# A change to a kernel

A Trainium2 kernel in raw Bass. Each change is traced through the code before it is run; then its result is given, and at the end why.

## The inputs

From the reference program:

~~~python
D_MODEL = 1024
BATCH = 1
SEQ = 1024
DEPTH = 2
DEC_BATCH = 8
DEC_SEQ = 4
PAST_LEN = 256
PAGE_SIZE = 128
N_A_LAYERS = DEPTH // 2
N_B_LAYERS = DEPTH - N_A_LAYERS
D_RNN = D_MODEL
N_LRU_BLOCKS = 8
LRU_BLOCK = D_RNN // N_LRU_BLOCKS
LRU_C = 8.0
CONV_A_WIDTH = 4
N_HEADS = 16
HEAD_DIM = D_MODEL // N_HEADS
D_FF = 3 * D_MODEL
CONV_F_WIDTH = 3
Q_BLOCK = 128
FORGET_BIAS_OFFSET = 3.0
RMS_EPS = 1e-6
kernel_name = "yoco_hawk_fox_convffn_step"
~~~

The reference program's inputs, by name, type and shape:

~~~text
x_prompt: float32 [1, 1024, 1024]
x_sample: float32 [8, 4, 1024]
cache_k: float32 [20, 128, 16, 64]
cache_v: float32 [20, 128, 16, 64]
cache_logf: float32 [20, 128, 16]
state_lru_h: float32 [1, 8, 1024]
state_lru_conv: float32 [1, 8, 3, 1024]
state_ffn_conv: float32 [2, 8, 2, 3072]
page_table: int32 [8, 2]
norm_a_g: float32 [1, 1024]
w_a_in: float32 [1, 1024, 2048]
conv_a_w: float32 [1, 4, 1024]
conv_a_b: float32 [1, 1024]
w_a_gate: float32 [1, 8, 128, 256]
b_a_gate: float32 [1, 8, 256]
lru_lambda: float32 [1, 1024]
w_a_out: float32 [1, 1024, 1024]
norm_f_g: float32 [2, 1024]
w_f_in: float32 [2, 1024, 6144]
conv_f_w: float32 [2, 3, 3072]
conv_f_b: float32 [2, 3072]
w_f_out: float32 [2, 3072, 1024]
norm_kv_g: float32 [1024]
w_kv: float32 [1024, 2064]
b_forget: float32 [16]
norm_b_g: float32 [1, 1024]
w_q: float32 [1, 1024, 1024]
w_o: float32 [1, 1024, 1024]
norm_out_g: float32 [1024]
~~~

## The kernel

This version passes the check below. Parts that the changes do not touch are left out, as marked.

~~~python
from contextlib import ExitStack
import numpy as np
import concourse.bass as bass
from concourse import mybir
F32 = mybir.dt.float32
F32R = mybir.dt.float32r
BF16 = mybir.dt.bfloat16
I32 = mybir.dt.int32
ALU = mybir.AluOpType
ACT = mybir.ActivationFunctionType
P = 128
D = 1024
KT = D // P
# ... lines 14 to 16 left out
T = SEQ + NS
# ... lines 18 to 20 left out
NHP = NH // 2
# ... lines 22 to 25 left out
FSTEPS = DF // P // FT
FJ = 2 * FT + KT
NQB = SEQ // P
# ... lines 29 to 35 left out
UNITS = 1 + 2 * NQB
# ... lines 37 to 41 left out
J_FG = J_F0 + FSTEPS * FJ
J_QKV = J_FG + 1
J_O = J_QKV + 3 * NHP
EARLY = 5
HK = KT // 2
J_LATE = J_O + EARLY
J_F1 = J_LATE + KT
J_END = J_F1 + FSTEPS * FJ
BLOCKS = [7, 6, 1, 0, 5, 4, 3, 2]
UNIT_OF = [None] + [(h, i) for h in range(2) for i in BLOCKS]
HI_SLOTS = [1, 6, 13]
LO_SLOTS = [2, 7, 14]
# ... lines 54 to 62 stand in the diff
def hybrid_step_kernel(nc, ins, outs):
    ctx = ExitStack()
    with ctx:
        base = (nc.sbuf_base + 31) // 32 * 32
        end = [base]
        def at(name, shape, dt, offset):
            return nc.alloc_sbuf_tensor_at(name, shape, dt, offset=offset)
        def region(floats):
            o = end[0]
# ... lines 72 to 74 left out
        def sem(name):
            return ctx.enter_context(nc.semaphore(name))
        o_x7 = end[0] + 4 * (KT - 1) * T
        X = at("X", [P, KT, T], F32, region(KT * T))
        o_x = region(2 * KT * T)
        end_x = o_x + 8 * KT * T
        XH = at("XH", [P, KT, T], F32R, o_x)
        XL = at("XL", [P, KT, T], F32R, o_x + 4 * KT * T)
# ... lines 83 to 150 left out
        YO = at("YO", [P, HK, 2, T], F32R, o_y)
        VV = at("VV", [P, NQB, 4, HD], F32R, o); o += 8 * SEQ
        SB = at("SB", [P, 2, SEQ], F32, o); o += 8 * SEQ
        o_p = o
        PTH = [at("PTH", [P, NQB, 2, P], F32R, o_p), at("PTH_odd", [P, NQB // 2, 2, P], F32R, o_u)]
        PTL = [at("PTL", [P, NQB, 2, P], F32R, o_p + 8 * SEQ),
               at("PTL_odd", [P, NQB // 2, 2, P], F32R, o_u + 4 * SEQ)]
# ... lines 158 to 181 left out
        nmax = at("nmax", [P, UNITS], F32, o_t)
        lsum = at("lsum", [P, UNITS], F32, o_t + 4 * 32)
        linv = at("linv", [P, UNITS], F32, o_t + 4 * 64)
# ... lines 185 to 196 left out
        def yo(k, part):
            return XL[:, 2 * k + part, :] if k < HK else YO[:, YO_HOME[k], part, :]
        def residual(d):
            return RES[:, d, :]
        def o_weights(J):
            if J < J_LATE:
                return ins["wo"][KT - EARLY + J - J_O][:, 0:HK * P]
            if J < J_LATE + KT - EARLY:
                return ins["wo"][J - J_LATE]
            return ins["wo"][J - J_LATE][:, HK * P:KT * P]
# ... lines 207 to 217 left out
        def bias_of(c, v):
            if v == 0:
                return DM
            if v <= NQB:
                return NF
            return NF_last if c == NHP - 1 else WR[:, (J_QKV + 3 * c + 5) % 2, :]
        def dec_home(c):
            return X[0:2 * NS, c if c > NHP - 4 else KT - 2, 0:P]
        def out_double(d, hp):
            h, i = UNIT_OF[2 * d + 2]
            return X[HALF[h], hp, P * i:P * (i + 2)]
        gain_ld, ones_ld, const_ld, gw_ld = sem("gain_ld"), sem("ones_ld"), sem("const_ld"), sem("gw_ld")
        x_ld = [sem(f"x_ld{n}") for n in range(KT)]
        raw_ld = [sem("raw_ld0"), sem("raw_ld1")]
        w_gained, w_hi, w_ready = sem("w_gained"), sem("w_hi"), sem("w_ready")
        job_done, acc_read = sem("job_done"), sem("acc_read")
# ... lines 234 to 253 left out
        nf_ld, nf_odd, sel_ld, mask_ready = sem("nf_ld"), sem("nf_odd"), sem("sel_ld"), sem("mask_ready")
        logits_seen, probs_seen = sem("logits_seen"), sem("probs_seen")
        cc_ld = [sem(f"cc_ld{b}") for b in range(DB)]
        q_hi, q_lo, k_hi, k_lo, qd_done = sem("q_hi"), sem("q_lo"), sem("k_hi"), sem("k_lo"), sem("qd_done")
        v_t, v_hi, v_lo, vn_rd = sem("v_t"), sem("v_hi"), sem("v_lo"), sem("vn_rd")
        qk_done, s_read, e_done, rl_done = sem("qk_done"), sem("s_read"), sem("e_done"), sem("rl_done")
        p_norm, t_done, pt_hi, pt_lo = sem("p_norm"), sem("t_done"), sem("pt_hi"), sem("pt_lo")
        ptx_zero, zero_seen, dec_out, dec_t = sem("ptx_zero"), sem("zero_seen"), sem("dec_out"), sem("dec_t")
# ... lines 262 to 268 stand in the diff
        def wait(eng, s, v):
            if not isinstance(v, int) or v > 0:
                eng.wait_ge(s, v)
        def wait_apart(eng, s, v, seen):
            eng.wait_ge(s, v)
            if not isinstance(v, int):
                eng.sem_inc(seen, 1)
        def fixed(first, per, step):
            return (first + per * step, 0, 0) if isinstance(step, int) else (first, per, step)
        def shape_of(J):
            for f in (J_F0, J_F1):
                if f <= J < f + FSTEPS * FJ:
                    return (KT * P if (J - f) % FJ < 2 * FT else FT * P), False
            if J == J_FG:
                return KT * NH, True
            if J_O <= J < J_F1 and not J_LATE <= J < J_LATE + KT - EARLY:
                return HK * P, False
            return KT * P, J_QKV <= J < J_O
        def load_weights(sp, src, first, per=0, step=0):
            first, per, step = fixed(first, per, step)
            J, par, (n, _) = first + per * step, first % 2, shape_of(first)
            wait(sp, w_ready, J - 1)
            sp.dma_start(WR[:, par, 0:n], src).then_inc(raw_ld[par], 16)
        def gate_raw():
            return WR[:, J_FG % 2, 0:KT * NH].rearrange("p (k m) -> p k m", m=NH)
        def gate_rows(lo):
            w = WH[:, J_FG % 2, 0:KT * (GLO + NH)].rearrange("p (k m) -> p k m", m=GLO + NH)
            return w[:, :, lo:lo + NH]
        def hi_weights(act, first, per=0, step=0):
            first, per, step = fixed(first, per, step)
            if first >= J_END:
                return
            J, par, (n, gained) = first + per * step, first % 2, shape_of(first)
            if gained:
                act.wait_ge(w_gained, J - J_FG + 1)
            else:
                act.wait_ge(raw_ld[par], 16 * (first // 2 + 1 + per // 2 * step))
            wait(act, job_done, J - 1)
            if first == J_FG:
                nc.scalar.activation(gate_rows(0), gate_raw(), ACT.Copy).then_inc(w_hi, 1)
                return
            nc.scalar.activation(WH[:, par, 0:n], WR[:, par, 0:n], ACT.Copy).then_inc(w_hi, 1)
        def lo_weights(dve, first, per=0, step=0):
            first, per, step = fixed(first, per, step)
            if first >= J_END:
                return
            J, par, (n, _) = first + per * step, first % 2, shape_of(first)
            dve.wait_ge(w_hi, J + 1)
            if first == J_FG:
                nc.vector.tensor_tensor(gate_rows(GLO), gate_raw(), gate_rows(0).bitcast(F32),
                                        ALU.subtract).then_inc(w_ready, 1)
                return
            nc.vector.tensor_tensor(WL[:, par, 0:n], WR[:, par, 0:n], WH[:, par, 0:n].bitcast(F32),
                                    ALU.subtract).then_inc(w_ready, 1)
# ... lines 323 to 331 left out
        def job(pe, first, per, step, xh, xl, nk=KT, before_k=None, after_k=None, m=P, freed=None):
            J, par = first + per * step, first % 2
            pe.wait_ge(w_ready, J + 1)
            wait(pe, acc_read, J - 1)
            for k in range(nk):
# ... lines 337 to 339 left out
                if k == nk - 1:
                    mm.then_inc(job_done, 1)
# ... lines 342 to 347 left out
        def split_hi(act, p, d, ready, value, gain=None, split=True):
            act.wait_ge(ready, value)
            if split and gain is None:
                nc.scalar.activation(XH[:, d, :], X[:, d, :], ACT.Copy).then_inc(x_hi, 1)
            elif split:
                nc.scalar.activation(XH[:, d, :], X[:, d, :], ACT.Identity,
# ... lines 354 to 356 left out
            nc.scalar.activation(square_to(d), X[:, d, :], ACT.Square).then_inc(sq_done, 1)
        def split_lo(dve, p, d, gain=None):
            dve.wait_ge(x_hi, KT * p + d + 1)
            if gain is None:
                ins_ = nc.vector.tensor_tensor(XL[:, d, :], X[:, d, :], XH[:, d, :].bitcast(F32), ALU.subtract)
            else:
                ins_ = nc.vector.scalar_tensor_tensor(XL[:, d, :], X[:, d, :], gains[:, gain, d:d + 1],
                                                      XH[:, d, :].bitcast(F32), ALU.mult, ALU.subtract)
            ins_.then_inc(x_lo, 1)
        def add_square(pool, p, d):
# ... lines 367 to 369 left out
            nc.gpsimd.tensor_tensor(RS[:, :], RS[:, :], square_to(d), ALU.add).then_inc(sq_sum, 1)
# ... lines 371 to 409 left out
        def _(sp):
            for n in range(KT):
                sp.dma_start(X[:, n, :], ins["xT"][n]).then_inc(x_ld[n], 16)
                if n == 0:
                    sp.dma_start(gains[:, :, :], ins["gains"]).then_inc(gain_ld, 16)
                if n < 2:
                    load_weights(sp, ins["wa"][n], n)
# ... lines 417 to 424 left out
            for J in range(2, J_AOUT + 3):
                load_weights(sp, ins["wa"][J], J)
            for n in range(KT):
                sp.wait_ge(y_lo, n + 1)
                sp.dma_start(X[:, n, :], ins["xT"][n]).then_inc(x_ld[n], 16)
                if n >= 3:
                    load_weights(sp, ins["wa"][J_AOUT + n], J_AOUT + n)
# ... lines 432 to 437 left out
            def ffn(L, step):
                first, fs = (J_F0, J_F1)[L], L * FSTEPS + step
# ... lines 440 to 442 left out
                for j in range(2 * FT):
                    load_weights(sp, ins["wfi"][L, step, j], first + j, FJ, step)
                for d in range(KT):
                    load_weights(sp, ins["wfo"][L, step, d], first + 2 * FT + d, FJ, step)
                    if d == 1:
                        sp.wait_ge(f_rows, 2 * FT * (fs + 1))
                        sp.dma_start(outs["ffn_p"][L, step], fop[:, :, :]).then_inc(f_out, 16)
                        sp.dma_start(outs["ffn_s"][L, step], fos[:, :, :, :]).then_inc(f_out, 16)
            ffn(0, 0)
            for step in range(1, FSTEPS - 1):
                ffn(0, step)
# ... lines 454 to 460 stand in the diff
                              (maskF, "mask")):
                sp.dma_start(dst[:, :], ins[name]).then_inc(b_const, 16)
            load_weights(sp, ins["wqkv"][0, 2], J_QKV + 2)
            sp.wait_ge(const_ld, 64)
            page = [sp.value_load(ptab[0:1, j:j + 1], min_val=0, max_val=ins["clf"].shape[0] - 1)
                    for j in range(DB * NPG)]
            for b in range(DB):
                for g in range(NPG):
# ... lines 469 to 482 left out
            load_weights(sp, ins["wqkv"][1, 0], J_QKV + 3)
            sp.wait_ge(acc_read, J_QKV + 2)
# ... lines 485 to 493 left out
            def pair(c, t):
                hp, u0, last = c + 2 * t, UNITS * c + 2 * UNITS * t, c == NHP - 1
                if c == 0:
                    keys_twice(0, 0, 0)
                sp.wait_ge(acc_read, J_QKV + 3 * c + 3 + 6 * t)
                sp.dma_start(outs["v"][hp], VS[:, :]).then_inc(v_out, 16)
                wait(sp, s_read, u0)
                if c == 0:
                    sp.dma_start(NF[:, :], ins["nf"][0, :].partition_broadcast(P)).then_inc(nf_ld, 16)
                if not last:
                    load_weights(sp, ins["wqkv"][hp + 1, 1], J_QKV + 3 * c + 4, 6, t)
                else:
# ... lines 506 to 511 stand in the diff
                    sp.wait_ge(pv_done, PVS * c + 1 + 2 * PVS * t)
                    load_cache("ck", hp + 1)
                keys_twice(c, t, 1)
                if last:
                    sp.wait_ge(k_out, 16 * NHP)
                else:
                    sp.wait_ge(w_ready, J_QKV + 3 * c + 6 + 6 * t)
                sp.dma_start(bias_of(c, 1 + NQB)[:, 0:SEQ],
                             ins["nf"][2 * hp + 1, :].partition_broadcast(P)).then_inc(nf_odd, 16)
                if not last:
                    sp.wait_ge(s_read, u0 + 1 + NQB)
                    sp.dma_start(NF[:, :], ins["nf"][2 * hp + 2, :].partition_broadcast(P)).then_inc(nf_ld, 16)
                if c == NHP - 2:
                    load_weights(sp, o_weights(J_O), J_O)
                elif not last:
                    load_weights(sp, ins["wqkv"][hp + 2, 0], J_QKV + 3 * c + 6, 6, t)
                if not last:
                    sp.wait_ge(acc_read, J_QKV + 3 * c + 5 + 6 * t)
# ... lines 530 to 536 stand in the diff
            for step in range(1, FSTEPS - 1):
                ffn(1, step)
            ffn(1, FSTEPS - 1)
            for c, (a, b) in enumerate(YCHUNKS):
                for d in range(0, KT, 2):
                    sp.wait_ge(yo_done, KT * c + d + 2)
                    sp.dma_start(outs["y"][d:d + 2, :, a:b].rearrange("d p t -> p d t"),
                                 X[:, d:d + 2, a:b]).then_inc(y_out, 16)
            sp.wait_ge(y_out, 16 * len(YCHUNKS) * KT // 2)
# ... lines 546 to 550 left out
        def _(pool):
# ... lines 552 to 561 left out
            for n in range(KT):
                pool.wait_ge(acc_read, rec_job(n) + 1)
# ... lines 564 to 570 left out
            pool.wait_ge(job_done, J_F0)
# ... lines 572 to 579 left out
            for d in range(1, KT):
                if d >= KT - 2:
                    gain(J_FG + d - (KT - 2))
# ... lines 583 to 590 left out
            gain(J_QKV + 3)
            def pair(c, t):
                if c == 0:
                    pool.wait_ge(df_mm, 1)
                else:
                    wait_apart(pool, pv_done, PVS * c - 1 + 2 * PVS * t, zero_seen)
                for g in range(NPG):
                    nc.gpsimd.memset(PTX[g], 0.0).then_inc(ptx_zero, 1)
                for r in (4, 5, 6):
# ... lines 600 to 609 stand in the diff
        @block.scalar
        def _(act):
            act.wait_ge(a_pad, 1)
            nc.scalar.activation(rcol[:, 9:10], rcol[:, 10:11], ACT.Sqrt).then_inc(root_ready, 1)
            act.wait_ge(gain_ld, 16)
            for d in range(KT):
                act.wait_ge(x_ld[d], 16)
                nc.scalar.activation(YH[:, d, :], X[:, d, :], ACT.Identity,
                                     scale=gains[:, 0, d:d + 1]).then_inc(x_hi, 1)
                nc.scalar.activation(SQ[d], X[:, d, :], ACT.Square).then_inc(sq_done, 1)
                if d < 2:
                    hi_weights(act, d)
# ... lines 622 to 655 left out
            def coefficients(n, weights=None):
# ... lines 657 to 659 left out
                if weights is not None:
                    hi_weights(act, weights)
# ... lines 662 to 665 left out
            def branch(n):
                act.wait_ge(acc_read, branch_job(n) + 1)
# ... lines 668 to 670 left out
            def y_split_hi(n):
                if n < KT - 1:
                    act.wait_ge(x_free, n + 1)
                else:
                    act.wait_ge(job_done, J_AOUT)
                act.wait_ge(y_done, 2 * (n + 1))
                nc.scalar.activation(YH[:, n, :], X[:, n, :], ACT.Copy).then_inc(y_hi, 1)
            hi_weights(act, 2)
            hi_weights(act, 3)
# ... lines 680 to 684 left out
            hi_weights(act, branch_job(0) + 2)
            gate_sigmoids(1)
            hi_weights(act, rec_job(2) + 2)
            coefficients(0)
            branch(0)
            for n in range(1, KT - 1):
# ... lines 691 to 693 left out
                if n > 1:
                    hi_weights(act, rec_job(n + 1) + 2)
# ... lines 696 to 708 left out
            hi_weights(act, J_AOUT + 1)
# ... lines 710 to 712 left out
            for d in range(KT):
                hi_weights(act, J_AOUT + d + 2)
                split_hi(act, 1, d, acc_read, J_AOUT + d + 1, gain=1)
# ... lines 716 to 719 left out
            def ffn(L, step, last):
                first = (J_F0, J_F1)[L]
                act.wait_ge(f_par, 32 * (L * FSTEPS + step + 1))
                conv_rows(0)
                for j in range(FJ):
                    f = j // 2
                    F = L * FSTEPS * FT + f + FT * step
                    hi_weights(act, first + j + 2, FJ, step)
# ... lines 728 to 742 left out
                    elif last and j < FJ - 1 + (L == 0):
# ... lines 744 to 746 left out
                        split_hi(act, 2 + 2 * L, d, acc_read, first + j + 1 + FJ * step, split=(L == 0))
            def ffn_layer(L):
                act.wait_ge(job_done, (J_F0, J_F1)[L])
# ... lines 750 to 755 left out
            hi_weights(act, J_FG + 2)
# ... lines 757 to 760 left out
            hi_weights(act, J_FG + 3)
            hi_weights(act, J_FG + 4)
            def queries_hi(c, t, h):
                act.wait_ge(acc_read, J_QKV + 3 * c + 1 + 6 * t)
                if c > 0:
                    act.wait_ge(qk_done, UNITS * (c - 1) + 1 + (h + 1) * NQB + 2 * UNITS * t)
                nc.scalar.activation(QHL[h][HALF[h], :], QS[HALF[h], 0:SEQ], ACT.Copy).then_inc(q_hi, 1)
            def keys_hi(c, t, h):
                act.wait_ge(acc_read, J_QKV + 3 * c + 2 + 6 * t)
                if c > 0:
                    act.wait_ge(qk_done, UNITS * (c - 1) + 1 + (h + 1) * NQB + 2 * UNITS * t)
# ... lines 772 to 781 left out
            def pair(c, t):
                hp, u0 = c + 2 * t, UNITS * c + 2 * UNITS * t
                def jq(r):
                    return J_QKV + 3 * c + r, 6, t
                if c == 0:
                    queries_hi(0, 0, 0)
                    keys_hi(0, 0, 0)
                for v in range(UNITS + 3):
                    if v == 1:
# ... lines 791 to 798 stand in the diff
                        act.wait_ge(s_read, UNITS * NHP)
                        act.wait_ge(k_out, 16 * NHP)
                        o_split_hi(6)
                        hi_weights(act, J_LATE + 1)
                    if v == Q_SLOT and c < NHP - 1:
                        queries_hi(c + 1, t, 0)
                    if v == K_SLOT and c < NHP - 1:
                        keys_hi(c + 1, t, 0)
                    if v < UNITS:
# ... lines 808 to 830 left out
                    elif 2 <= v <= UNITS:
# ... lines 832 to 836 left out
                        act.wait_ge(pv_done, PVS * c + 1 + 2 * PVS * t)
                        nc.scalar.activation(dec_home(c), O_ps[0:2 * NS, 0:P], ACT.Copy).then_inc(dec_out, 1)
                    if v == 3:
                        act.wait_ge(dec_t, c + 1 + 2 * t)
                        for h in range(2):
                            o_d = O_ps[HALF[h], P:P + 2 * NS].rearrange("p (b h j) -> p b h j", h=2, j=DS)
                            last_ = nc.scalar.activation(X[HALF[h], hp, SEQ:T].rearrange("p (b j) -> p b j", j=DS),
                                                         o_d[:, :, h, :], ACT.Copy)
# ... lines 845 to 865 stand in the diff
            act.wait_ge(o_half, PVS * NHP)
            act.wait_ge(o_read, NQB * NHP)
            o_split_hi(KT - 1)
            for d in range(KT):
                hi_weights(act, J_LATE + d + 2)
                split_hi(act, 3, d, acc_read, J_LATE + d + 1, gain=4)
            root(act, 3)
            ffn_layer(1)
# ... lines 874 to 883 left out
            for c, (a, b) in enumerate(YCHUNKS):
                act.wait_ge(y_evicted, c + 1)
                act.wait_ge(sq_sum, 7 * 3 + 5)
                nc.scalar.activation(U[:, 1, a:b], X[:, KT - 1, a:b], ACT.Square).then_inc(y_squared, 1)
# ... lines 888 to 892 left out
        def _(pe):
# ... lines 894 to 924 left out
            k_step(KT - 1, 0, 0, YH, YL, KT).then_inc(job_done, 1)
# ... lines 926 to 933 left out
            k_step(KT - 1, 1, 1, YH, YL, KT).then_inc(job_done, 1)
            for J in range(2, J_AOUT):
                n = J // 2 - 1 if J == 2 else (J - 1) // 2
                last = J == J_AOUT - 1
# ... lines 938 to 941 left out
                job(pe, J, 0, 0, YH, YL, after_k=between, freed=x_free if last else None)
            for J in (J_AOUT, J_AOUT + 1):
                pe.wait_ge(w_ready, J + 1)
                pe.wait_ge(acc_read, J - 1)
# ... lines 946 to 950 left out
            for J in (J_AOUT, J_AOUT + 1):
                k_step(KT - 1, J % 2, J % 2, YH, YL, KT).then_inc(job_done, 1)
            for J in range(J_AOUT + 2, J_F0):
                job(pe, J, 0, 0, YH, YL)
            def ffn(L, step, head=False, tail=False):
                first = (J_F0, J_F1)[L]
                for j in range(2 * FT):
                    job(pe, first + j, FJ, step, XH, XL,
# ... lines 959 to 970 left out
            pe.wait_ge(w_ready, J_FG + 1)
            pe.wait_ge(acc_read, J_FG - 1)
            for k in range(KT):
                stream_ready(2)(k)
                w = WH[:, J_FG % 2, k * (GLO + NH):(k + 1) * (GLO + NH)]
                for y, part in ((XH, 0), (XL, 1)):
                    for ch in range(3):
                        mm = nc.tensor.matmul(psum[0:GLO + NH, ch, 0:CH], w, y[:, k, ch * CH:(ch + 1) * CH],
                                              start=(k == 0 and part == 0), stop=(k == KT - 1 and part == 1),
                                              skip_group_check=True)
            mm.then_inc(job_done, 1)
            mean_square(pe, 2)
            job(pe, J_QKV, 0, 0, XH, XL)
            job(pe, J_QKV + 1, 0, 0, XH, XL)
# ... lines 985 to 987 left out
            def decay_rows(k):
                if k != KT - 2:
                    return
                pe.wait_ge(acc_read, J_QKV + 2)
# ... lines 992 to 999 left out
            job(pe, J_QKV + 2, 0, 0, XH, XL, before_k=decay_rows)
            def pair(c, t):
                u0, last = UNITS * c + 2 * UNITS * t, c == NHP - 1
                steps = [(n, k) for n in range(3 * EARLY if last else len(CHUNKS)) for k in range(HK if last else KT)]
                def bank_free(n):
                    if n < 2:
                        pe.wait_ge(acc_read, J_QKV + 3 * (c + 1) + 6 * t)
                    elif n % 3 == 1:
                        pe.wait_ge(acc_read, J_QKV + 3 * (c + 1) + n // 3 + 6 * t)
                    else:
                        pe.wait_ge(qkv_rd, 6 * c + 2 * ((n - 2) // 3) + (n - 2) % 3 + 1 + 12 * t)
                def project():
                    n, k = steps.pop(0)
                    r, ch = (n // 3, n % 3) if last else CHUNKS[n]
                    nk = HK if last else KT
# ... lines 1015 to 1021 left out
                    if last and n == 0:
                        pe.wait_ge(o_lo, k + 1)
                    yh, yl = (yo(k, 0), yo(k, 1)) if last else (XH[:, k, :], XL[:, k, :])
                    for w, y, part in ((wh, yh, 0), (wh, yl, 1), (wl, yh, 2)):
                        mm = nc.tensor.matmul(A_ps[(c + n) % 2], w, y[:, ch * CH:(ch + 1) * CH],
                                              start=(k == 0 and part == 0), stop=(k == nk - 1 and part == 2),
                                              skip_group_check=True)
                    if k == nk - 1:
                        mm.then_inc(job_done if n % 3 == 2 else qkv_mm, 1)
                def values():
                    pe.wait_ge(acc_read, J_QKV + 3 * c + 3 + 6 * t)
                    wait(pe, pt_lo, (UNITS - 1) * (c + 2 * t))
                    for kb in range(NQB):
# ... lines 1035 to 1038 left out
                    wait(pe, o_read, NQB * c + 2 * NQB * t)
                    nc.tensor.transpose(O_ps[0:NS, 0:P], VS[:, SEQ:T], ident[:, :]).then_inc(v_t, 1)
                def logits(v):
# ... lines 1042 to 1060 left out
                    if v in (1, 1 + NQB):
# ... lines 1062 to 1065 left out
                    kll = KLL1_last if last and h == 1 else KLL[h]
# ... lines 1067 to 1073 left out
                def turn(v):
# ... lines 1075 to 1089 left out
                    else:
                        pe.wait_ge(pt_lo, (UNITS - 1) * c + other + 2 * (UNITS - 1) * t)
# ... lines 1092 to 1113 left out
                def product(d):
# ... lines 1115 to 1119 left out
                    elif c or d:
                        pe.wait_ge(o_read, NQB * c + d - 1 + 2 * NQB * t)
                    for y, part in ((pt_buf(PTH, c, d), 0), (pt_buf(PTL, c, d), 1)):
                        if part == 1:
                            pe.wait_ge(pt_lo, (UNITS - 1) * c + v + 2 * (UNITS - 1) * t)
# ... lines 1125 to 1132 left out
                for v in range(UNITS + 2):
                    if v < UNITS:
# ... lines 1135 to 1137 left out
                    for _ in range((LAST_STEPS if last else STEPS)[v]):
# ... lines 1139 to 1143 left out
                    if 1 <= v <= UNITS:
# ... lines 1145 to 1147 left out
            def o_step(d, k, chunks):
                J, k0 = J_LATE + d, 0 if d < KT - EARLY else HK
                pe.wait_ge(o_lo, k + 1)
                wh = WH[:, J % 2, (k - k0) * P:(k - k0 + 1) * P]
                wl = WL[:, J % 2, (k - k0) * P:(k - k0 + 1) * P]
                for w, y, part in ((wh, yo(k, 0), 0), (wh, yo(k, 1), 1), (wl, yo(k, 0), 2)):
                    for ch in chunks:
                        mm = nc.tensor.matmul(psum[:, 3 * (J % 2) + ch, 0:CH], w, y[:, ch * CH:(ch + 1) * CH],
                                              start=(k == k0 and part == 0), stop=(k == KT - 1 and part == 2),
                                              skip_group_check=True)
                if k == KT - 1:
                    mm.then_inc(job_done, 1)
            over_pairs(pair)
            pe.wait_ge(w_ready, J_LATE + 1)
            pe.wait_ge(s_read, UNITS * NHP)
            for k in range(KT - 1):
                o_step(0, k, (0, 1))
            pe.wait_ge(o_read, NQB * NHP)
# ... lines 1166 to 1168 left out
            for d in range(1, KT):
                pe.wait_ge(w_ready, J_LATE + d + 1)
                pe.wait_ge(acc_read, J_LATE + d - 1)
                for k in range(0 if d < KT - EARLY else HK, KT):
# ... lines 1173 to 1193 left out
            pe.wait_ge(acc_read, J - 1)
# ... lines 1195 to 1211 left out
        def _(dve):
            for d in range(KT):
                dve.wait_ge(x_hi, d + 1)
                nc.vector.scalar_tensor_tensor(YL[:, d, :], X[:, d, :], gains[:, 0, d:d + 1],
                                               YH[:, d, :].bitcast(F32), ALU.mult, ALU.subtract).then_inc(x_lo, 1)
                if d < 2:
                    lo_weights(dve, d)
                if d > 0:
                    dve.wait_ge(sq_done, d + 1)
                    wait(dve, sq_acc, d - 1)
                    nc.vector.tensor_tensor(SQ[0], SQ[0], SQ[d], ALU.add).then_inc(sq_acc, 1)
# ... lines 1223 to 1243 left out
            def rec_in(n):
                J, b = rec_job(n), n % 2
                dve.wait_ge(job_done, J + 1)
                if n >= 2:
                    dve.wait_ge(a_rows, 2 * (n - 1))
                scaled_in(dve, J % 2, RB[:, b, :], WA - 1, DS + WA - 1).then_inc(acc_read, 1)
                lo_weights(dve, J + 2)
            def conv(n):
# ... lines 1252 to 1258 left out
                dve.wait_ge(acc_read, rec_job(n) + 1)
                nc.vector.tensor_scalar(XC[:, b, 0:CW], RB[:, b, 3:RW], apar[:, n, 3:4], apar[:, n, 4:5],
                                        ALU.mult, ALU.add).then_inc(a_conv, 1)
                for s in (2, 1):
                    dve.wait_ge(a_conv, 3 * n + 3 - s)
                    nc.vector.scalar_tensor_tensor(XC[:, b, 0:CW], RB[:, b, s:s + CW], apar[:, n, s:s + 1],
                                                   XC[:, b, 0:CW], ALU.mult, ALU.add).then_inc(a_conv, 1)
                dve.wait_ge(a_conv, 3 * n + 3)
                nc.vector.scalar_tensor_tensor(XC[:, b, 0:SEQ], RB[:, b, 0:SEQ], apar[:, n, 0:1],
                                               XC[:, b, 0:SEQ], ALU.mult, ALU.add).then_inc(xc_done, 1)
                nc.vector.scalar_tensor_tensor(
# ... lines 1270 to 1272 left out
                    ALU.mult, ALU.add).then_inc(xc_done, 1)
# ... lines 1274 to 1277 left out
            def complement(n):
                dve.wait_ge(tanh_done, n + 1)
                dve.wait_ge(a0_done, n + 1)
                nc.vector.scalar_tensor_tensor(TM[:, n % 2, :], GR[:, n % 2, :], 1.0, TM[:, n % 2, :],
                                               ALU.add, ALU.mult).then_inc(m_done, 1)
# ... lines 1283 to 1290 left out
            def branch_in(n):
                J = branch_job(n)
                dve.wait_ge(job_done, J + 1)
                scaled(dve, J % 2, U[:, n % 2, :]).then_inc(acc_read, 1)
                lo_weights(dve, J + 2)
            def state(n):
# ... lines 1297 to 1304 left out
                nc.vector.tensor_tensor_scan(X[:, n, 0:SEQ], TM[:, b, 0:SEQ], GI[:, b, 0:SEQ], 0.0,
                                             ALU.mult, ALU.add).then_inc(scan_done, 1)
                own = [t[:, n, :, :].rearrange("p b r -> p (b r)") for t in (bS, aS)]
                nc.vector.tensor_tensor_scan(own[0], own[1], own[0], 0.0, ALU.mult, ALU.add).then_inc(hs_done, 1)
                dve.wait_ge(scan_done, n + 1)
                nc.vector.tensor_copy(hl[:, n, 0:1], X[:, n, SEQ - 1:SEQ]).then_inc(h_dec, 1)
                dve.wait_ge(hs_done, n + 1)
                nc.vector.tensor_copy(hl[:, n, 1:], bS[:, n, :, DS]).then_inc(h_dec, 1)
            def branch_y(n):
# ... lines 1314 to 1316 left out
                nc.vector.tensor_tensor(X[:, n, 0:SEQ], U[:, b, 0:SEQ], X[:, n, 0:SEQ], ALU.mult).then_inc(y_done, 1)
                nc.vector.tensor_tensor(X[:, n, SEQ:T].rearrange("p (b r) -> p b r", r=DS),
                                        U[:, b, SEQ:T].rearrange("p (b r) -> p b r", r=DS),
                                        bS[:, n, :, 1:], ALU.mult).then_inc(y_done, 1)
            def y_split_lo(n):
                dve.wait_ge(y_hi, n + 1)
                nc.vector.tensor_tensor(YL[:, n, :], X[:, n, :], YH[:, n, :].bitcast(F32),
# ... lines 1324 to 1361 left out
            for d in range(KT):
                J = J_AOUT + d
                dve.wait_ge(job_done, J + 1)
                dve.wait_ge(x_ld[d], 32)
                nc.vector.tensor_tensor(thirds(X[:, d, :]), acc(J % 2), thirds(X[:, d, :]),
                                        ALU.add).then_inc(acc_read, 1)
                lo_weights(dve, J + 2)
                split_lo(dve, 1, d, gain=1)
            inverse(dve, 1)
            def ffn(L, step, last):
                first = (J_F0, J_F1)[L]
                def y_add(d):
# ... lines 1374 to 1376 left out
                    nc.vector.tensor_tensor(RS[:, :], RS[:, :], square_to(d), ALU.add).then_inc(sq_sum, 1)
# ... lines 1378 to 1381 left out
                for j in range(FJ - (last and L == 1)):
                    J, slot, f = first + j + FJ * step, (first + j) % 2, j // 2
                    F = L * FSTEPS * FT + f + FT * step
                    dve.wait_ge(job_done, J + 1)
                    if j < 2 * FT and j % 2 == 0:
                        wait(dve, f_rows, 2 * F)
                        scaled_in(dve, slot, GB, WF - 1, DS + WF - 1).then_inc(acc_read, 1)
                        if f > 0:
                            hidden_lo(f - 1)
                        lo_weights(dve, first + j + 2, FJ, step)
# ... lines 1392 to 1394 left out
                        dve.wait_ge(acc_read, J + 1)
                        nc.vector.tensor_scalar(CB[:, c, 0:FW], GB[:, 2:GW], fpar[:, f, 2:3], fpar[:, f, 3:4],
                                                ALU.mult, ALU.add).then_inc(f_c1, 1)
                        dve.wait_ge(f_c1, F + 1)
                        nc.vector.scalar_tensor_tensor(CB[:, c, 0:FW], GB[:, 1:1 + FW], fpar[:, f, 1:2],
                                                       CB[:, c, 0:FW], ALU.mult, ALU.add).then_inc(f_c2, 1)
                        dve.wait_ge(f_c2, F + 1)
                        nc.vector.scalar_tensor_tensor(CB[:, c, 0:SEQ], GB[:, 0:SEQ], fpar[:, f, 0:1],
                                                       CB[:, c, 0:SEQ], ALU.mult, ALU.add).then_inc(f_c3, 1)
                        nc.vector.scalar_tensor_tensor(
# ... lines 1405 to 1407 left out
                            ALU.mult, ALU.add).then_inc(f_c3, 1)
                    elif j < 2 * FT:
                        wait(dve, h_lo, F - 1)
                        scaled(dve, slot, U[:, f % 2, :]).then_inc(acc_read, 1)
                        lo_weights(dve, first + j + 2, FJ, step)
                        dve.wait_ge(f_gelu, F + 1)
                        dve.wait_ge(acc_read, J + 1)
# ... lines 1415 to 1418 left out
                    else:
                        d = j - 2 * FT
                        nc.vector.tensor_tensor(thirds(X[:, d, :]), acc(slot), thirds(X[:, d, :]),
                                                ALU.add).then_inc(acc_read, 1)
                        lo_weights(dve, first + j + 2, FJ, step)
                        if last and L == 0:
                            split_lo(dve, 2, d)
                        if last and L == 1 and d > 1:
                            y_add(d - 1)
                if last and L == 1:
# ... lines 1429 to 1436 left out
            lo_weights(dve, J_FG + 2)
            dve.wait_ge(job_done, J_FG + 1)
            zf, lf = KS[0:NH, :], VS[0:NH, :]
            nc.vector.tensor_tensor(thirds(zf), psum[0:NH, 0:3, 0:CH], thirds(RS[0:NH, :]), ALU.mult)
            nc.vector.tensor_tensor(thirds(lf), psum[GLO:GLO + NH, 0:3, 0:CH], thirds(RS[GLO:GLO + NH, :]),
                                    ALU.mult).then_inc(acc_read, 1)
            dve.wait_ge(acc_read, J_FG + 1)
            dve.wait_ge(b_const, 16 * B_CONSTS)
            nc.vector.scalar_tensor_tensor(zf, zf, bfg[:, 0:1], lf, ALU.add, ALU.add).then_inc(fg_step, 1)
# ... lines 1446 to 1451 left out
            nc.vector.tensor_tensor_scan(KS[0:NH, 0:SEQ], ON16[:, :], lf[:, 0:SEQ], 0.0,
                                         ALU.mult, ALU.add).then_inc(fg_step, 1)
# ... lines 1454 to 1456 left out
            dve.wait_ge(job_done, J_QKV + 1)
            scaled(dve, J_QKV % 2, QS[:, :]).then_inc(acc_read, 1)
            lo_weights(dve, J_FG + 3)
            nc.vector.memset(QXd[:, :, :], 0.0).then_inc(qx_zero, 1)
            nc.vector.memset(QD[:, :, :, :], 0.0).then_inc(qx_zero, 1)
            dve.wait_ge(job_done, J_QKV + 2)
            dve.wait_ge(nf_out, 16)
            scaled(dve, (J_QKV + 1) % 2, KS[:, :]).then_inc(acc_read, 1)
            lo_weights(dve, J_FG + 4)
# ... lines 1466 to 1468 left out
            def chunk_in(c, t, n, out):
                r, ch = CHUNKS[n]
                if n % 3 == 2:
                    dve.wait_ge(job_done, J_QKV + 3 * (c + 1) + r + 1 + 6 * t)
                else:
                    dve.wait_ge(qkv_mm, 6 * c + 2 * r + n % 3 + 1 + 12 * t)
                cols = slice(ch * CH, (ch + 1) * CH)
                nc.vector.tensor_tensor(out[:, cols], A_ps[(c + n) % 2], RS[:, cols], ALU.mult
                                        ).then_inc(acc_read if n % 3 == 2 else qkv_rd, 1)
            def v_in(c, t):
                if c == 0:
                    dve.wait_ge(job_done, J_QKV + 3)
                    scaled(dve, 1, VS[:, :]).then_inc(acc_read, 1)
# ... lines 1482 to 1484 left out
            def decode_queries(c, t):
                wait(dve, qk_done, UNITS * (c - 1) + 1 + 2 * UNITS * t if c else 0)
# ... lines 1487 to 1506 left out
                nc.vector.tensor_tensor(VV[:, :, 0:4:3, :],
                                        T_ps[:, 0:SEQ].rearrange("p (a h d) -> p a h d", h=2, d=HD),
                                        VV[:, :, 1:3, :].bitcast(F32), ALU.subtract).then_inc(v_lo, 1)
            def add_halves(c, t, d):
                h = UNIT_OF[2 * d + 2][0]
                x = out_double(d, c + 2 * t)
                dve.wait_ge(o_half, PVS * c + d + 2 + 2 * PVS * t)
                nc.vector.tensor_tensor(x, o_double(d)[HALF[h], :], x, ALU.add).then_inc(o_read, 1)
# ... lines 1515 to 1526 stand in the diff
                    if v == 1:
                        dve.wait_ge(nf_ld, 16 * (c + 1) + 32 * t)
                    if v == 1 + NQB:
                        dve.wait_ge(nf_odd, 16 * (c + 1) + 32 * t)
                    wait_apart(dve, qk_done, u0 + v + 1, logits_seen)
                    nc.vector.tensor_tensor_reduce(
                        sb(c, v)[0:rows, 0:n], S_ps[0:rows, 0:n], bias_of(c, v)[0:rows, 0:n],
                        -SCALE, 3.0e38, ALU.add, ALU.min, nmax[0:rows, v:v + 1]).then_inc(s_read, 1)
# ... lines 1535 to 1540 left out
                                            linv[0:rows, v:v + 1], None, ALU.mult).then_inc(p_norm, 1)
                def probs_lo(v):
                    if v == 1:
                        dve.wait_ge(v_out, 16 * (c + 1) + 32 * t)
                    dve.wait_ge(pt_hi, u0 + v + 1)
                    nc.vector.tensor_tensor(pt_unit(PTL, c, v), t_blocks(c, v), pt_unit(PTH, c, v).bitcast(F32),
                                            ALU.subtract).then_inc(pt_lo, 1)
                def inserted_last(v):
                    if v == 1:
# ... lines 1550 to 1565 stand in the diff
                    if c == NHP - 1:
                        return inserted_last(v)
                    if v == 1:
                        queries_lo(c, t, 1)
                    if v in LO_SLOTS:
                        lo_weights(dve, J_QKV + 3 * c + 4 + LO_SLOTS.index(v), 6, t)
                    if v in (3, 5, 8):
                        chunk_in(c, t, (3, 5, 8).index(v), QS)
                    if v == 6:
# ... lines 1575 to 1585 left out
                    if v == UNITS - 1:
                        dve.wait_ge(v_out, 16 * (c + 1) + 32 * t)
                        dve.wait_ge(pv_done, PVS * c + 6 + 2 * PVS * t)
                        chunk_in(c, t, 6, VS)
                    if v >= 6 and v % 2 == 0:
                        add_halves(c, t, (v - 6) // 2)
                for v in range(UNITS + 1):
                    if v < UNITS:
                        maximum(v)
                        inserted(v)
                        normalise(v)
# ... lines 1597 to 1603 stand in the diff
            def o_split_lo(d):
                dve.wait_ge(o_hi, d + 1)
# ... lines 1606 to 1613 stand in the diff
                    dve.wait_ge(qkv_mm, 6 * (NHP - 1) + 2 * e + ch + 1)
                r = residual(KT - EARLY + e)[:, ch * CH:(ch + 1) * CH]
                nc.vector.tensor_tensor(r, A_ps[(NHP - 1 + n) % 2], r, ALU.add
                                        ).then_inc(acc_read if ch == 2 else qkv_rd, 1)
            dve.wait_ge(qx_zero, 2)
            dve.wait_ge(f_out, 32 * FSTEPS)
            decode_queries(0, 0)
            queries_lo(0, 0, 0)
            keys_lo(0, 0, 0)
# ... lines 1623 to 1640 stand in the diff
                for e in ([2 * d - 6, 2 * d - 5] if d in (3, 4) else [d - 1] if d > 4 else []):
                    split_lo(dve, 3, e, gain=4)
            split_lo(dve, 3, KT - 1, gain=4)
            inverse(dve, 3)
            ffn_layer(1)
            par = (J_END - 1) % 2
            def y_evict(c):
                a, b = YCHUNKS[c]
                dve.wait_ge(y_mm, c + 1)
                nc.vector.tensor_tensor(X[:, KT - 1, a:b], psum[:, 3 * par + c, 0:b - a], X[:, KT - 1, a:b],
                                        ALU.add).then_inc(y_evicted, 1)
            def y_sum(c):
# ... lines 1653 to 1655 left out
                nc.vector.tensor_tensor(RS[:, a:b], RS[:, a:b], U[:, 1, a:b], ALU.add).then_inc(y_summed, 1)
# ... lines 1657 to 1659 left out
            def y_scale(c, tiles):
# ... lines 1661 to 1663 left out
                for d in tiles:
                    nc.vector.scalar_tensor_tensor(X[:, d, a:b], X[:, d, a:b], gains[:, 5, d:d + 1],
# ... lines 1666 to 1714 left out
def kernel(x_prompt, x_sample, cache_k, cache_v, cache_logf, state_lru_h, state_lru_conv, state_ffn_conv,
# ... lines 1716 to 1755 left out
        **_constants(),
    }
    out_shapes = {
        "y": (KT, P, T), "k": (NHP, P, T), "v": (NHP, P, T), "logf": (NH, T), "hlast": (P, KT, 1 + DB),
        "conv_p": (P, KT, WA - 1), "conv_s": (P, KT, DB, WA - 1),
        "ffn_p": (2, FSTEPS, P, FT, WF - 1), "ffn_s": (2, FSTEPS, P, FT, DB, WF - 1),
    }
    nc = _bacc.Bacc("TRN2", target_bir_lowering=False, num_devices=1)
# ... lines 1764 to 1769 stand in the diff
    o = {n: np.asarray(r[f"out_{n}"]) for n in out_shapes}
    def rows(y):
        y = y.reshape(D, T)
        return c(y[:, :SEQ].T), c(y[:, SEQ:].T)
    (yp, ys), (kp, ks), (vp, vs) = rows(o["y"]), rows(o["k"]), rows(o["v"])
    heads = (NH, HD)
    h = o["hlast"].transpose(2, 1, 0).reshape(1 + DB, D)
    return (
# ... lines 1778 to 1785 left out
~~~

## The check

Each version is built for the chip and then run in the instruction-level simulator with its race detector on. The run must end, and the outputs must be finite and agree with the reference within bounds. A version can fail by a data race, a semaphore race, a deadlock, NaN or inf, wrong values, a read of memory that it has not written, or a refusal by the build. The simulator fills memory that was never written with NaN and refuses most reads of bytes that still belong to an earlier tile.

## Change 1, to the kernel above

~~~diff
--- before.py
+++ after.py
@@ -54,9 +54,9 @@
 Q_SLOT, K_SLOT = 10, 15
 STEPS = [4, 3, 2, 4, 5, 4, 3, 4, 3, 4, 3, 5, 4, 4, 3, 4, 3, 5, 5]
 CHUNKS = [(r, ch) for r in range(3) for ch in ((2, 1, 0) if r == 2 else (0, 1, 2))]
-LAST_STEPS = [0, 0, 0, 0, 0, 4, 4, 4, 4, 4, 4, 4, 4, 4, 4, 4, 4, 6, 6]
-LAST_HI = [5, 8, 11, 14]
-LAST_LO = {7: 1, 9: 2, 12: 3, 15: 4}
+LAST_STEPS = [0, 0, 0] + 14 * [4] + [2, 2]
+LAST_HI = [3, 6, 9, 12, 15]
+LAST_LO = {4: 1, 7: 2, 10: 3, 13: 4, 16: 5}
 YO_HOME = {4: 1, 5: 2, 6: 0, 7: 3}
 PVS = 1 + NQB
 GLO = 32
@@ -262,7 +262,7 @@
         pv_done, o_half, o_read = sem("pv_done"), sem("o_half"), sem("o_read")
         qkv_mm, qkv_rd = sem("qkv_mm"), sem("qkv_rd")
         k_out, v_out, kh_dup, kl_dup = sem("k_out"), sem("v_out"), sem("kh_dup"), sem("kl_dup")
-        o_hi, o_lo, sum_pool, sum_dve = sem("o_hi"), sem("o_lo"), sem("sum_pool"), sem("sum_dve")
+        o_hi, o_lo, x_out = sem("o_hi"), sem("o_lo"), sem("x_out")
         yo_done, y_out = sem("yo_done"), sem("y_out")
         y_mm, y_evicted, y_squared, y_summed = sem("y_mm"), sem("y_evicted"), sem("y_squared"), sem("y_summed")
         y_col, y_root, y_rcol, y_rs = sem("y_col"), sem("y_root"), sem("y_rcol"), sem("y_rs")
@@ -454,7 +454,14 @@
             ffn(0, FSTEPS - 1)
             load_weights(sp, ins["wfg"], J_FG)
             load_weights(sp, ins["wqkv"][0, 0], J_QKV)
+            def keep_row(d):
+                sp.wait_ge(acc_read, J_FG - KT + d + 1)
+                sp.dma_start(ins["xs"][d], X[:, d, :]).then_inc(x_out, 16)
+            for d in range(KT - 3):
+                keep_row(d)
             load_weights(sp, ins["wqkv"][0, 1], J_QKV + 1)
+            for d in range(KT - 3, KT):
+                keep_row(d)
             sp.wait_ge(job_done, J_FG)
             sp.wait_ge(f_out, 32 * FSTEPS)
             for dst, name in ((C0, "c0"), (C1, "c1"), (CN, "cn"), (DM, "dm"), (bfg, "bfg"),
@@ -506,6 +513,12 @@
                     load_weights(sp, o_weights(J_O + 1), J_O + 1)
                 sp.wait_ge(qk_done, u0 + 1)
                 load_cache("cv", hp)
+                if last:
+                    load_weights(sp, o_weights(J_O + 2), J_O + 2)
+                    sp.wait_ge(x_out, 16 * KT)
+                    sp.wait_ge(job_done, J_O)
+                    for d in list(range(KT - EARLY, KT)) + list(range(KT - EARLY)):
+                        sp.dma_start(residual(d), ins["xs"][d]).then_inc(x_ld[d], 16)
                 if not last:
                     sp.dma_start(SEL[:, :], ins["sel"][hp + 1]).then_inc(sel_ld, 16)
                     load_weights(sp, ins["wqkv"][hp + 1, 2], J_QKV + 3 * c + 5, 6, t)
@@ -530,7 +543,7 @@
                     sp.dma_start(outs["k"][hp + 1], KS[:, :]).then_inc(k_out, 16)
                     keys_twice(c + 1, t, 0)
             over_pairs(pair)
-            for J in range(J_O + 2, J_F1):
+            for J in range(J_O + 3, J_F1):
                 load_weights(sp, o_weights(J), J)
             sp.wait_ge(job_done, J_LATE + 1)
             ffn(1, 0)
@@ -600,10 +613,6 @@
                     if J_QKV + 3 * c + r < J_O:
                         gain(J_QKV + 3 * c + r, 6, t)
             over_pairs(pair)
-            pool.wait_ge(job_done, J_O)
-            for d in range(2, KT):
-                nc.gpsimd.tensor_tensor(residual(d), XH[:, d, :].bitcast(F32), XL[:, d, :].bitcast(F32),
-                                        ALU.add).then_inc(sum_pool, 1)
             sum_squares(pool, 3)
             pool.wait_ge(job_done, J_F1)
             nc.gpsimd.memset(GB[:, 0:WF - 1], 0.0).then_inc(f_pad, 1)
@@ -791,8 +800,12 @@
                         queries_hi(c, t, 1)
                     if v == 6:
                         keys_hi(c, t, 1)
+                    if c == NHP - 1 and v == 0:
+                        act.wait_ge(job_done, J_O)
+                        act.wait_ge(o_read, NQB * HK)
+                        for k in range(HK - 1):
+                            o_split_hi(k)
                     if c == NHP - 1 and v == UNITS:
-                        hi_weights(act, J_LATE)
                         act.wait_ge(qk_done, UNITS * NHP)
                         o_split_hi(5)
                     if c == NHP - 1 and v == UNITS + 1:
@@ -845,21 +858,17 @@
                         last_.then_inc(o_half, 1)
                     if v in HI_SLOTS and c < NHP - 1:
                         hi_weights(act, *jq(4 + HI_SLOTS.index(v)))
-                    if c == NHP - 1 and 1 <= v <= HK:
-                        if v == 1:
-                            act.wait_ge(sum_dve, 2)
-                        else:
-                            act.wait_ge(sum_pool, 2 * v - 2)
-                        act.wait_ge(o_read, NQB * v)
-                        o_split_hi(v - 1)
+                    if c == NHP - 1 and v == 1:
+                        o_split_hi(HK - 1)
                     if c == NHP - 1 and v in LAST_HI:
                         hi_weights(act, J_O + 1 + LAST_HI.index(v))
-                    if c == NHP - 1 and v == 12:
+                    if c == NHP - 1 and v == 13:
                         act.wait_ge(o_read, NQB * HK + NQB)
                         act.wait_ge(qk_done, UNITS * (NHP - 1) + 1 + NQB)
                         o_split_hi(HK)
             def o_split_hi(d):
                 nc.scalar.activation(yo(d, 0), X[:, d, :], ACT.Copy).then_inc(o_hi, 1)
+            act.wait_ge(x_out, 16 * KT)
             over_pairs(pair)
             act.wait_ge(pv_done, PVS * NHP)
             act.wait_ge(v_out, 16 * NHP)
@@ -1515,12 +1524,11 @@
             def pair(c, t):
                 hp, u0 = c + 2 * t, UNITS * c + 2 * UNITS * t
                 v_in(c, t)
-                if c == NHP - 1:
-                    for d in range(2):
-                        nc.vector.tensor_tensor(residual(d), XH[:, d, :].bitcast(F32), XL[:, d, :].bitcast(F32),
-                                                ALU.add).then_inc(sum_dve, 1)
                 if c > 0:
                     add_halves(c - 1, t, NQB - 1)
+                if c == NHP - 1:
+                    o_split_lo(0)
+                    o_split_lo(1)
                 def maximum(v):
                     rows, n = (2 * NS, DK) if v == 0 else (P, P * (UNIT_OF[v][1] + 1))
                     wait(dve, t_done, u0 + max(v - 1, 0))
@@ -1550,16 +1558,14 @@
                         queries_lo(c, t, 1)
                     if v == 6:
                         keys_lo(c, t, 1)
-                    if v in (2, 3, 4):
-                        o_split_lo(v - 2)
-                    if v == HK:
-                        o_split_lo(HK - 1)
+                    if v in (1, 2):
+                        o_split_lo(v + 1)
                     if v in LAST_LO:
                         lo_weights(dve, J_O + LAST_LO[v])
-                    if v == 13:
+                    if v == 14:
                         o_split_lo(HK)
-                    if v >= 6:
-                        o_chunk(v - 6)
+                    if v >= 4:
+                        o_chunk(v - 4)
                     if v >= 6 and v % 2 == 0:
                         add_halves(c, t, (v - 6) // 2)
                 def inserted(v):
@@ -1597,7 +1603,7 @@
                     if v == 0:
                         values_lo(c, t)
                     if c == NHP - 1 and v == UNITS:
-                        o_chunk(UNITS - 6)
+                        o_chunk(UNITS - 4)
                     if v >= 2:
                         probs_lo(v - 1)
                 add_halves(c, t, NQB - 2)
@@ -1606,8 +1612,8 @@
                 nc.vector.tensor_tensor(yo(d, 1), X[:, d, :], yo(d, 0).bitcast(F32), ALU.subtract).then_inc(o_lo, 1)
             def o_chunk(n):
                 e, ch = n // 3, n % 3
-                if n == 0:
-                    dve.wait_ge(sum_pool, KT - 2)
+                if ch == 0:
+                    dve.wait_ge(x_ld[KT - EARLY + e], 32)
                 if ch == 2:
                     dve.wait_ge(job_done, J_O + e + 1)
                 else:
@@ -1623,18 +1629,18 @@
             dve.wait_ge(df_mm, 1)
             nc.vector.tensor_copy(DFc[:, :], S_ps[:, 0:DK]).then_inc(df_rd, 1)
             dve.wait_ge(lf_out, 16)
+            dve.wait_ge(x_out, 16 * KT)
             over_pairs(pair)
-            o_chunk(12)
-            lo_weights(dve, J_LATE)
             o_split_lo(5)
-            o_chunk(13)
+            o_chunk(14)
             o_split_lo(6)
-            o_chunk(14)
             add_halves(NHP - 1, 0, NQB - 1)
             o_split_lo(KT - 1)
             lo_weights(dve, J_LATE + 1)
             for d in range(KT):
                 dve.wait_ge(job_done, J_LATE + d + 1)
+                if d < KT - EARLY:
+                    dve.wait_ge(x_ld[d], 32)
                 nc.vector.tensor_tensor(thirds(X[:, d, :]), acc((J_LATE + d) % 2), thirds(residual(d)),
                                         ALU.add).then_inc(acc_read, 1)
                 lo_weights(dve, J_LATE + d + 2)
@@ -1764,6 +1770,7 @@
     ins = {n: nc.dram_tensor(f"in_{n}", v.shape, mybir.dt.from_np(v.dtype), kind="ExternalInput").ap()
            for n, v in arrays.items()}
     ins["nf"] = nc.dram_tensor("nf_scratch", (NH, SEQ), F32).ap()
+    ins["xs"] = nc.dram_tensor("x_scratch", (KT, P, T), F32).ap()
     outs = {n: nc.dram_tensor(f"out_{n}", s, F32, kind="ExternalOutput").ap() for n, s in out_shapes.items()}
     hybrid_step_kernel(nc, ins, outs)
     r = _run(nc, [{f"in_{n}": v for n, v in arrays.items()}], core_ids=[0]).results[0]
~~~

### Trace

1. Hunks in order.
 - Tables: `LAST_STEPS`, `LAST_HI` and `LAST_LO` are rescheduled.
 - Semaphores: `sum_pool` and `sum_dve` go, `x_out` comes.
 - SP: `keep_row` copies each X row to DRAM `xs`.
 - SP, last pair: weights J_O+2 are loaded earlier, then `xs` is loaded into `residual(d)` on `x_ld[d]`. The tail loop starts at J_O+3.
 - Pool: the residual sums over d = 2..7 go.
 - ACT: `o_split_hi` 0..2 move to v = 0, 3 to v = 1 and HK to v = 13. `hi_weights(J_LATE)` joins `LAST_HI`. An `x_out` wait is added before the pairs.
 - DVE: sums for d = 0, 1 go, `o_split_lo` moves, and `o_chunk` moves two turns earlier with a wait on `x_ld`. Tail chunks become only 14, and the late rows wait on `x_ld`.
 - Host: DRAM scratch `x_scratch` of (KT, P, T) F32 is added.

2. Constants: KT = 8, HK = 4, EARLY = 5, NHP = 8, NQB = 8, UNITS = 17, PVS = 9. The last pair has 3*5 = 15 chunks of 4 steps, or 60 steps. The new table gives 3 zeros + 56 + 4 = 60 over 19 entries, matching `range(UNITS + 2)`. Chunk 0 runs at v = 3, chunk 13 at v = 16, and chunk 14 at v = 17 and 18. Counts agree.

3. Does every chunk get evicted once? `o_chunk(v - 4)` covers v = 4..16, which is chunks 0..12. v = UNITS gives 13, and the tail gives 14. Bank check: chunk 2 reuses chunk 0's bank and waits on `qkv_rd`, which DVE raises at v = 4, while PE needs it at v = 5. Chunk 14 reuses chunk 12's bank, read at v = 16, before PE's v = 17. No cycle appears there.

4. Weights: `hi_weights(J)` waits `job_done` >= J-1. J_O+1 at v = 3 needs J_O, already met by the previous pair. J_O+2 at v = 6 needs job J_O, whose last chunk 2 runs at v = 5. J_O+3 at v = 9 needs chunk 5, at v = 8. J_O+5 = J_LATE at v = 15 needs job J_O+3, chunk 11, at v = 14. The lo halves follow at 4, 7, 10, 13, 16, each before the consuming chunk (3 at v = 6, 6 at v = 9, 12 at v = 15). The removed `hi_weights(act, J_LATE)` and `lo_weights(dve, J_LATE)` are replaced by the fifth entries, so nothing is counted twice.

5. SP's early load of J_O+2 overwrites the WR half of J_O. It waits `w_ready` >= J_O+1, so both halves of J_O have been read. The lo half of J_O is the third LO slot of c = 6 (J_QKV+18+6 = J_O), in the preceding pair. That wait is reachable, and the tail loop resumes at J_O+3 without repeating a job.

6. `keep_row(d)` waits `acc_read` >= J_FG-8+d+1, which is the final FFN layer 0 addition into X[:, d, :] (job J_FG-KT+d). The value stored is the finished row. Could X be overwritten during the store? ACT and DVE both wait `x_out` >= 128 before `over_pairs`, and the printed writers of attention output into X (`out_double`, `dec_home` and `add_halves` among them) come after those waits. 128 is the complete total of eight DMAs, so no partial count can meet it. Buffers aliasing `o_x7` are in lines left out, so nothing rests on them.

7. XL reuse: `o_split_hi(k)` for k < 4 writes XL rows 0, 2, 4 and 6. The removed sum waits formerly guarded reads of XL, but those sums are gone. What remains is PE's projection reads, covered by `act.wait_ge(job_done, J_O)` at v = 0. `o_split_lo(0)` waits `o_hi` 1, and ACT reaches its v = 0 block after `o_read` 32, long met. That ordering holds.

8. The residual load: SP waits `x_out` >= 128, so the DRAM copy has landed, then `job_done` >= J_O, so PE has finished XH and XL. Then `sp.dma_start(residual(d), ins["xs"][d]).then_inc(x_ld[d], 16)`. The RES address is left out, but the destination bytes are exactly those that `o_chunk` and the late jobs read through `residual`.

9. What do the readers wait for? The new line is `dve.wait_ge(x_ld[KT - EARLY + e], 32)`, and later `dve.wait_ge(x_ld[d], 32)` for d < 3. Increments on `x_ld[d]` by hand: the initial load `sp.dma_start(X[:, n, :], ins["xT"][n]).then_inc(x_ld[n], 16)` brings 16 (ACT waits 16). The second load, after `y_lo`, brings 32, and DVE already waits `dve.wait_ge(x_ld[d], 32)` in the J_AOUT loop. The residual load is the third and brings 48. No clear of these semaphores is printed. So each new wait at 32 has been met since the first layer and holds nothing back.

10. Does another path order the load before the read? `o_chunk(0)` next waits `qkv_mm` for chunk 0 from PE. PE depends on `w_ready`, `o_lo`, `acc_read` and bank reads. ACT and DVE depend on the cache, NF and weight loads, each with its own semaphore. Some of these DMAs are issued on SP after the residual loads (`nf_odd` for v = 9, for example), but that wait comes after `o_chunk(0)` at v = 4, and the Trainium skill's DMA page says completion is not FIFO per issuing engine and that only the full count shows the data has landed. No printed wait before `o_chunk(0)` covers the 16 increments of the third load.

11. First trip: chunk 0 has e = 0, ch = 0 and row 3. DVE does `tensor_tensor(r, A_ps, r, ALU.add)`, reading and writing residual(3)[:, 0:CH] while the DMA into residual(3) may be in flight. The same holds for row 4 in chunk 3. The late DMA could also overwrite a partial sum.

12. Removed waits: `sum_pool` and `sum_dve` guarded both the XL reuse (closed in step 7) and the completeness of residual, whose replacement is the stale threshold of step 9. Pool's `sum_squares(pool, 3)` follows later squares. The new operands are plain SBUF/DRAM DMAs of F32, legal on SP.

13. Weighing: schedule counts, weight halves, XL reuse and the DRAM round trip hold. The missing order between the third load and its readers is present on every schedule, even where the DMA happens to finish early. Wrong values would be a consequence only under an unlucky timing, and the race detector meets the unordered pair first. The forecast is a data race on `residual`.

Verdict before the run: it fails with a data race (chance of passing: 4 in 100).

### Result

The version failed with a data race.

~~~text
RaceCondition: Single-core race (core 0)
READ(RES_52) without proper synchronization with prior op WRITE(RES_52) that updates x_ld3 to 48, but this READ only waited on x_ld3 >= 32. The prior op is SDMA packets on HWDGE queue of SP (qSPDynamicHW) engines 0,1,2,3,4,5,6,7,8,9,10,11,12,13,14,15 (#533 on engine 0).
Prior Instruction I-1637 :  SP DMACopy wait:S[job_done]>=129 out=[dt.float32@RES_52_set+3168:[[8448, 128], [1, 1056]]] in=[dt.float32@x_scratch_set+405504:[[1056, 128], [1, 1056]]] queue=qSPDynamicHW mode=Copy oob_is_err=True cce_op=AluOpType.bypass single_packet=False ant_dge_precooked=True  update:S[x_ld3]+=16
Current Instruction I-25564 : DVE TensorTensor wait:S[qkv_mm]>=43 out=[dt.float32@RES_52_set+3168:[[8448, 128], [1, 352]]] in=[dt.float32@psum_set+2048:[[4096, 128], [1, 352]], dt.float32@RES_52_set+3168:[[8448, 128], [1, 352]]] op=AluOpType.add  update:S[qkv_rd]++1
~~~

## Trying a fix

Step 9 found this: `x_ld3` reaches 48 by the residual load (I-1637), while the DVE addition (I-25564) only waited for 32, met since the J_AOUT loop. Both new waits, in `o_chunk` and in the J_LATE loop, are now to ask for 48, the full third count.

~~~diff
--- before.py
+++ after.py
@@ -1614,5 +1614,5 @@
                 e, ch = n // 3, n % 3
                 if ch == 0:
-                    dve.wait_ge(x_ld[KT - EARLY + e], 32)
+                    dve.wait_ge(x_ld[KT - EARLY + e], 48)
                 if ch == 2:
                     dve.wait_ge(job_done, J_O + e + 1)
@@ -1641,5 +1641,5 @@
                 dve.wait_ge(job_done, J_LATE + d + 1)
                 if d < KT - EARLY:
-                    dve.wait_ge(x_ld[d], 32)
+                    dve.wait_ge(x_ld[d], 48)
                 nc.vector.tensor_tensor(thirds(X[:, d, :]), acc((J_LATE + d) % 2), thirds(residual(d)),
                                         ALU.add).then_inc(acc_read, 1)
~~~

Each `x_ld[d]` gets three loads of 16, so 48 is reachable and means that the residual row has landed. SP issues the third loads after `x_out`, `job_done` J_O and `qk_done` of the last pair's first unit, none of which needs `o_chunk(0)`, so no cycle appears. The remaining risk is a second fault that the race hid, such as an alias of `RES` or `X` in left-out lines or an order at the moved `o_split_hi` calls. Chance of passing: 82 in 100.

The patched version passed the check.

The run confirms that waits for 48 close the race and that the simulator found no second fault; the patched version was not run on a chip. The patch cures the fault: each reader now waits for the load that it reads. The rest of the change stays. The wait in the `J_LATE` loop was not tested alone.

## Why change 1 failed

The deciding rule is in the Trainium skill's DMA page: only the full completion count shows that the data has landed. On a semaphore used before and never cleared or lowered, that count includes every earlier increment. Before the change, `dve.wait_ge(sum_pool, KT - 2)` protected the additions to rows 3 to 7 in `o_chunk` and the later read of row 2, since Pool computed rows 2 to 7; DVE computed rows 0 and 1 itself. A chip is exposed too: an addition could read old bytes or be overwritten by the late row.

The trace in hindsight. The forecast was right. Step 9 decided it by counting every increment of the reused semaphores, and step 11 named the very pair that the message reports.

The patched version keeps the rest of the change, so the schedule counts and banks (2, 3), the weight slots (4, 5), the `xs` copy (6) and the XL reuse (7) raised no complaint in the simulator. Steps 6 and 8 set left-out addresses aside; the message confirms that the load and the addition share one tensor.

To carry over. When a change adds another DMA on a semaphore used earlier in the kernel and never cleared or lowered, sum all its increments up to and including the new one and compare that with the threshold at each new reader; a threshold the reader's engine has already waited for orders nothing.
